# Start-up order of the adaLN weight loads, an early start for the first output-projection groups ahead of the S5 norm sums, and the position of the LRU-half squares on the scalar engine

A Trainium2 kernel in raw Bass, reviewed for correctness before it was run.

## The reference

~~~python
import math
import jax, jax.numpy as jnp
from jax import lax
import numpy as np
D_MODEL = 1024
BATCH = 1
SEQ = 1024
DEPTH = 1
DEC_BATCH = 1
DEC_SEQ = 64
PAST_LEN = 512
CHUNK = 64
D_LRU = 512
N_LRU_HEADS = 8
LRU_HEAD_DIM = D_LRU // N_LRU_HEADS
CONV_WIDTH = 4
LRU_C = 8.0
D_S5 = 512
S5_GROUP = 16
N_S5_GROUPS = D_S5 // S5_GROUP
S5_STATE = 64
D_MIX = D_LRU + D_S5
D_IN = 2 * D_LRU + D_S5
PEER_HEADS = 8
PEER_NKEYS = 128
PEER_EXPERTS = PEER_NKEYS * PEER_NKEYS
PEER_DQ = 256
PEER_TOPK = 16
PEER_BLOCK = 256
EPS = 1e-6
kernel_name = "hybrid_rglru_s5_peer_stream_step"
def rmsnorm(x, g):
    xf = x.astype(jnp.float32)
    y = xf * lax.rsqrt(jnp.mean(xf * xf, axis=-1, keepdims=True) + EPS)
    return (y * g.astype(jnp.float32)).astype(x.dtype)
def causal_conv(xa, buf, w, b):
    t = xa.shape[1]
    xp = jnp.concatenate([buf.astype(xa.dtype), xa], axis=1)
    y = b + sum(xp[:, k:k + t] * w[k] for k in range(CONV_WIDTH))
    return y, xp[:, xp.shape[1] - (CONV_WIDTH - 1):]
def _lin_combine(left, right):
    a_l, b_l = left
    a_r, b_r = right
    return a_l * a_r, a_r * b_l + b_r
def _cplx_combine(left, right):
    alr, ali, blr, bli = left
    arr, ari, brr, bri = right
    return (arr * alr - ari * ali, arr * ali + ari * alr,
            arr * blr - ari * bli + brr, arr * bli + ari * blr + bri)
def rglru(xc, h0, w_a, b_a, w_x, b_x, lam):
    f32 = jnp.float32
    bsz, t, _ = xc.shape
    xf = xc.astype(f32)
    xh = xf.reshape(bsz, t, N_LRU_HEADS, LRU_HEAD_DIM)
    r = jax.nn.sigmoid(jnp.einsum("bthi,hij->bthj", xh, w_a.astype(f32)).reshape(bsz, t, D_LRU) + b_a.astype(f32))
    i = jax.nn.sigmoid(jnp.einsum("bthi,hij->bthj", xh, w_x.astype(f32)).reshape(bsz, t, D_LRU) + b_x.astype(f32))
    log_a = -LRU_C * r * jax.nn.softplus(-lam.astype(f32))
    a = jnp.exp(log_a)
    bt = jnp.sqrt(-jnp.expm1(2.0 * log_a)) * (i * xf)
    bt = bt.at[:, 0].add(a[:, 0] * h0.astype(f32))
    _, h = lax.associative_scan(_lin_combine, (a, bt), axis=1)
    return h, h[:, -1]
def s5_scan(u, s0_re, s0_im, a_re, a_im, log_dt, b_re, b_im, c_re, c_im, d):
    f32 = jnp.float32
    bsz, t, _ = u.shape
    ug = u.astype(f32).reshape(bsz, t, N_S5_GROUPS, S5_GROUP)
    lr, li = a_re.astype(f32), a_im.astype(f32)
    dt = jnp.exp(log_dt.astype(f32))[:, None]
    mag = jnp.exp(lr * dt)
    ab_re, ab_im = mag * jnp.cos(li * dt), mag * jnp.sin(li * dt)
    den = lr * lr + li * li
    nr = ab_re - 1.0
    f_re = (nr * lr + ab_im * li) / den
    f_im = (ab_im * lr - nr * li) / den
    br, bi = b_re.astype(f32), b_im.astype(f32)
    bb_re = f_re[..., None] * br - f_im[..., None] * bi
    bb_im = f_re[..., None] * bi + f_im[..., None] * br
    bu_re = jnp.einsum("btgi,gpi->btgp", ug, bb_re)
    bu_im = jnp.einsum("btgi,gpi->btgp", ug, bb_im)
    s0r, s0i = s0_re.astype(f32), s0_im.astype(f32)
    bu_re = bu_re.at[:, 0].add(ab_re * s0r - ab_im * s0i)
    bu_im = bu_im.at[:, 0].add(ab_re * s0i + ab_im * s0r)
    a_re_t = jnp.broadcast_to(ab_re, bu_re.shape)
    a_im_t = jnp.broadcast_to(ab_im, bu_re.shape)
    _, _, s_re, s_im = lax.associative_scan(_cplx_combine, (a_re_t, a_im_t, bu_re, bu_im), axis=1)
    y = (jnp.einsum("btgp,gip->btgi", s_re, c_re.astype(f32))
         - jnp.einsum("btgp,gip->btgi", s_im, c_im.astype(f32))
         + d.astype(f32).reshape(N_S5_GROUPS, S5_GROUP) * ug)
    return y.reshape(bsz, t, D_S5), s_re[:, -1], s_im[:, -1]
def peer(h, w_q, sub_keys, u_tab, v_tab):
    bsz, t, dm = h.shape
    n = bsz * t
    n_pad = -(-n // PEER_BLOCK) * PEER_BLOCK
    hf = jnp.pad(h.reshape(n, dm), ((0, n_pad - n), (0, 0)))
    blocks = hf.reshape(n_pad // PEER_BLOCK, PEER_BLOCK, dm)
    def one_block(xb):
        q = (xb @ w_q).reshape(PEER_BLOCK, PEER_HEADS, 2, PEER_DQ // 2)
        s = jnp.einsum("nhcd,hckd->nhck", q, sub_keys).astype(jnp.float32)
        v1, i1 = lax.top_k(s[:, :, 0], PEER_TOPK)
        v2, i2 = lax.top_k(s[:, :, 1], PEER_TOPK)
        cand = (v1[..., :, None] + v2[..., None, :]).reshape(PEER_BLOCK, PEER_HEADS, PEER_TOPK * PEER_TOPK)
        cidx = (i1[..., :, None] * PEER_NKEYS + i2[..., None, :]).reshape(PEER_BLOCK, PEER_HEADS, PEER_TOPK * PEER_TOPK)
        top_s, pos = lax.top_k(cand, PEER_TOPK)
        eidx = jnp.take_along_axis(cidx, pos, axis=-1)
        gate = jax.nn.softmax(top_s, axis=-1)
        act = jax.nn.gelu(jnp.einsum("nd,nhkd->nhk", xb, u_tab[eidx]).astype(jnp.float32))
        coef = (gate * act).astype(xb.dtype)
        return jnp.einsum("nhk,nhkd->nd", coef, v_tab[eidx])
    out = lax.map(one_block, blocks).reshape(n_pad, dm)[:n]
    return out.reshape(bsz, t, dm).astype(h.dtype)
def trunk_layer(x, c, conv_buf, h0, s0_re, s0_im,
                w_ada, b_ada, norm1, norm2, w_in, conv_w, conv_b,
                lru_wa, lru_ba, lru_wx, lru_bx, lru_lam,
                s5_a_re, s5_a_im, s5_log_dt, s5_b_re, s5_b_im, s5_c_re, s5_c_im, s5_d,
                s5_w_glu, s5_b_glu, gn_lru, gn_s5, w_out,
                peer_wq, peer_keys, peer_u, peer_v):
    mod = (jax.nn.silu(c) @ w_ada + b_ada)[:, None, :]
    sh1, sc1, g1, sh2, sc2, g2 = jnp.split(mod, 6, axis=-1)
    h = rmsnorm(x, norm1) * (1.0 + sc1) + sh1
    z = h @ w_in
    xa = z[..., :D_LRU]
    ga = z[..., D_LRU:2 * D_LRU]
    us = z[..., 2 * D_LRU:]
    xc, new_conv = causal_conv(xa, conv_buf, conv_w, conv_b)
    hl, h_last = rglru(xc, h0, lru_wa, lru_ba, lru_wx, lru_bx, lru_lam)
    y_lru = (hl * jax.nn.gelu(ga.astype(jnp.float32))).astype(x.dtype)
    ys, s_re, s_im = s5_scan(us, s0_re, s0_im, s5_a_re, s5_a_im, s5_log_dt,
                             s5_b_re, s5_b_im, s5_c_re, s5_c_im, s5_d)
    gy = jax.nn.gelu(ys).astype(x.dtype)
    y_s5 = gy * jax.nn.sigmoid(gy @ s5_w_glu + s5_b_glu)
    mix = jnp.concatenate([rmsnorm(y_lru, gn_lru), rmsnorm(y_s5, gn_s5)], axis=-1) @ w_out
    x = x + g1 * mix
    h = rmsnorm(x, norm2) * (1.0 + sc2) + sh2
    x = x + g2 * peer(h, peer_wq, peer_keys, peer_u, peer_v)
    return x, new_conv, h_last, s_re, s_im
def setup_inputs(seed: int = 0) -> dict:
    key = jax.random.key(seed)
    ks = iter(jax.random.split(key, 48))
    f32 = jnp.float32
    d, L, G, P = D_MODEL, DEPTH, N_S5_GROUPS, S5_STATE
    def nrm(shape, scale):
        return jax.random.normal(next(ks), shape, f32) * scale
    x_prompt = nrm((BATCH, SEQ, d), 1.0)
    x_sample = nrm((DEC_BATCH, DEC_SEQ, d), 1.0)
    cache_conv = nrm((L, DEC_BATCH, CONV_WIDTH - 1, D_LRU), 1.0)
    state_lru = nrm((L, DEC_BATCH, D_LRU), 0.5)
    state_s5_re = nrm((L, DEC_BATCH, G, P), 0.1)
    state_s5_im = nrm((L, DEC_BATCH, G, P), 0.1)
    c_prompt = nrm((BATCH, d), 1.0)
    c_sample = nrm((DEC_BATCH, d), 1.0)
    w_ada = nrm((L, d, 6 * d), 0.5 * d ** -0.5)
    b_ada = nrm((L, 6 * d), 0.02)
    norm1 = 1.0 + nrm((L, d), 0.02)
    norm2 = 1.0 + nrm((L, d), 0.02)
    w_in = nrm((L, d, D_IN), d ** -0.5)
    conv_w = nrm((L, CONV_WIDTH, D_LRU), CONV_WIDTH ** -0.5)
    conv_b = nrm((L, D_LRU), 0.02)
    lru_wa = nrm((L, N_LRU_HEADS, LRU_HEAD_DIM, LRU_HEAD_DIM), LRU_HEAD_DIM ** -0.5)
    lru_ba = nrm((L, D_LRU), 0.02)
    lru_wx = nrm((L, N_LRU_HEADS, LRU_HEAD_DIM, LRU_HEAD_DIM), LRU_HEAD_DIM ** -0.5)
    lru_bx = nrm((L, D_LRU), 0.02)
    a_c = jax.random.uniform(next(ks), (L, D_LRU), f32, 0.9, 0.999)
    s_lam = a_c ** (1.0 / LRU_C)
    lru_lam = jnp.log(s_lam) - jnp.log1p(-s_lam)
    s5_a_re = -0.5 + nrm((L, G, P), 0.01)
    s5_a_im = jnp.pi * jnp.arange(P, dtype=f32) + nrm((L, G, P), 0.01)
    s5_log_dt = jax.random.uniform(next(ks), (L, G), f32, math.log(1e-3), math.log(1e-1))
    s5_b_re = nrm((L, G, P, S5_GROUP), (2 * S5_GROUP) ** -0.5)
    s5_b_im = nrm((L, G, P, S5_GROUP), (2 * S5_GROUP) ** -0.5)
    s5_c_re = nrm((L, G, S5_GROUP, P), P ** -0.5)
    s5_c_im = nrm((L, G, S5_GROUP, P), P ** -0.5)
    s5_d = nrm((L, D_S5), 1.0)
    s5_w_glu = nrm((L, D_S5, D_S5), D_S5 ** -0.5)
    s5_b_glu = nrm((L, D_S5), 0.02)
    gn_lru = 1.0 + nrm((L, D_LRU), 0.02)
    gn_s5 = 1.0 + nrm((L, D_S5), 0.02)
    w_out = nrm((L, D_MIX, d), D_MIX ** -0.5)
    peer_wq = nrm((L, d, PEER_HEADS * PEER_DQ), d ** -0.5)
    peer_keys = nrm((L, PEER_HEADS, 2, PEER_NKEYS, PEER_DQ // 2), (PEER_DQ // 2) ** -0.5)
    peer_u = nrm((L, PEER_EXPERTS, d), d ** -0.5)
    peer_v = nrm((L, PEER_EXPERTS, d), PEER_HEADS ** -0.5)
    norm_f = 1.0 + nrm((d,), 0.02)
    return {"x_prompt": x_prompt, "x_sample": x_sample,
            "cache_conv": cache_conv, "state_lru": state_lru,
            "state_s5_re": state_s5_re, "state_s5_im": state_s5_im,
            "c_prompt": c_prompt, "c_sample": c_sample,
            "w_ada": w_ada, "b_ada": b_ada, "norm1": norm1, "norm2": norm2,
            "w_in": w_in, "conv_w": conv_w, "conv_b": conv_b,
            "lru_wa": lru_wa, "lru_ba": lru_ba, "lru_wx": lru_wx, "lru_bx": lru_bx, "lru_lam": lru_lam,
            "s5_a_re": s5_a_re, "s5_a_im": s5_a_im, "s5_log_dt": s5_log_dt,
            "s5_b_re": s5_b_re, "s5_b_im": s5_b_im, "s5_c_re": s5_c_re, "s5_c_im": s5_c_im,
            "s5_d": s5_d, "s5_w_glu": s5_w_glu, "s5_b_glu": s5_b_glu,
            "gn_lru": gn_lru, "gn_s5": gn_s5, "w_out": w_out,
            "peer_wq": peer_wq, "peer_keys": peer_keys, "peer_u": peer_u, "peer_v": peer_v,
            "norm_f": norm_f}
def reference(x_prompt, x_sample, cache_conv, state_lru, state_s5_re, state_s5_im,
              c_prompt, c_sample,
              w_ada, b_ada, norm1, norm2, w_in, conv_w, conv_b,
              lru_wa, lru_ba, lru_wx, lru_bx, lru_lam,
              s5_a_re, s5_a_im, s5_log_dt, s5_b_re, s5_b_im, s5_c_re, s5_c_im, s5_d,
              s5_w_glu, s5_b_glu, gn_lru, gn_s5, w_out,
              peer_wq, peer_keys, peer_u, peer_v, norm_f):
    layer_params = (w_ada, b_ada, norm1, norm2, w_in, conv_w, conv_b,
                    lru_wa, lru_ba, lru_wx, lru_bx, lru_lam,
                    s5_a_re, s5_a_im, s5_log_dt, s5_b_re, s5_b_im, s5_c_re, s5_c_im, s5_d,
                    s5_w_glu, s5_b_glu, gn_lru, gn_s5, w_out,
                    peer_wq, peer_keys, peer_u, peer_v)
    def run(x, c, conv, hl, sr, si):
        convs, hs, srs, sis = [], [], [], []
        for l in range(DEPTH):
            x, nc, nh, nsr, nsi = trunk_layer(x, c, conv[l], hl[l], sr[l], si[l],
                                              *[p[l] for p in layer_params])
            convs.append(nc)
            hs.append(nh)
            srs.append(nsr)
            sis.append(nsi)
        return (rmsnorm(x, norm_f), jnp.stack(convs), jnp.stack(hs),
                jnp.stack(srs), jnp.stack(sis))
    bp = x_prompt.shape[0]
    zero_conv = jnp.zeros((DEPTH, bp, CONV_WIDTH - 1, D_LRU), x_prompt.dtype)
    zero_lru = jnp.zeros((DEPTH, bp, D_LRU), jnp.float32)
    zero_s5 = jnp.zeros((DEPTH, bp, N_S5_GROUPS, S5_STATE), jnp.float32)
    y_prompt, conv_p, lru_p, s5re_p, s5im_p = run(x_prompt, c_prompt, zero_conv, zero_lru, zero_s5, zero_s5)
    y_sample, conv_s, lru_s, s5re_s, s5im_s = run(x_sample, c_sample, cache_conv, state_lru,
                                                  state_s5_re, state_s5_im)
    return (y_prompt, y_sample, conv_p, lru_p, s5re_p, s5im_p, conv_s, lru_s, s5re_s, s5im_s)
_drawn_inputs = setup_inputs
def setup_inputs(seed=0):
    import zlib
    import numpy as np
    out = dict(_drawn_inputs(seed))
    spreads = {}
    factors = {'norm1': 2.956,
     'norm2': 7.076,
     'lru_ba': 8.0,
     'lru_bx': 8.0,
     's5_a_re': 4.589,
     's5_c_re': 3.082,
     's5_c_im': 3.017,
     's5_b_glu': 8.0,
     'gn_lru': 8.0,
     'gn_s5': 8.0,
     'norm_f': 2.713}
    for name, (base, spread) in spreads.items():
        noise = np.random.default_rng([zlib.crc32(name.encode()), seed]).standard_normal(out[name].shape)
        drawn = base * np.exp(spread * noise) if base else spread * noise
        out[name] = __import__('jax').numpy.asarray(drawn.astype(out[name].dtype))
    for name, factor in factors.items():
        out[name] = (out[name] * factor).astype(out[name].dtype)
    return out
~~~

## The kernel before

This version passed the check below.

Parts that the change does not touch are left out, as marked.

~~~python
from contextlib import ExitStack
import concourse.bass as bass
from concourse import mybir
F32 = mybir.dt.float32
F32R = mybir.dt.float32r
U32 = mybir.dt.uint32
ALU = mybir.AluOpType
ACT = mybir.ActivationFunctionType
AX = mybir.AxisListType
P = 128
DM = 1024
DK = DM // P
SEQ, DSEQ = 1024, 64
NT = SEQ + DSEQ
L = 8
NC, NCS = SEQ // L, DSEQ // L
DL = 512
ML = DL // P
DIN = 3 * DL
CW = 4
LRU_C = 8.0
G, GS, SP = 32, 16, 64
PAIRS = G // 2
HEADS, TOPK, NKEYS = 8, 16, 128
NTILE = 9
EPS = 1e-6
SLOTS = NC + 1 + NCS + 1
SFLAT = PAIRS * SLOTS
CHUNKS = [(0, 3, 384), (3, 3, 384), (6, 2, 320)]
NS = 4
NSC = NS * P
ND = NT - NSC
NB = ND // 64
DCHUNKS = [(0, 5, 320), (5, 4, 256)]
NROWS = P * P
STEPS = NS * P // 8
TWO_PI = 6.283185307179586
MAGIC = 12582912.0
NEG = -3.0e38
NLINK = 20
NCAND = 4 * 16 + 12 * 4
PACK = {}
# ... lines 43 to 49 left out
NPACK = _at
ARENA = 49936
PRM = 49936
W1 = NC + 1 + NCS
NMOD = 32
X0, HT, WZ, WU = 0, 9216, 17920, 26112
WADA = (9216, 13312, 30208, 34304)
# ... lines 57 to 60 left out
XAP, XAS, XC, GA, TT = 26112, 8832, 0, 43760, 26112
RG, IG, TG, HS, YL = 9216, 13568, 17920, 0, 17920
WGLU, MODB = 22272, (35360, 4416, 6464, 13568, 15616)
MROW, MROW0, GYT, YS5, SQ = 38400, 17920, 26112, 34848, (30464, 13568)
YLH, WOH = 9216, 0
# ... lines 66 to 68 left out
IALL, PICK, WQ, KEYS, QT, SB, WK = 17920, 21376, 27136, 31232, 33280, 35456, 37760
CAND, CW2, D1, D0 = 38016, 40320, 42624, 44928
TURN = (23296, 24320, 25344, 4608, 5632, 6656, 7680)
NTURN, TPH = 7, 14
HHI, HLO, RING, UR, UH, YSP, GATE, UVI, HROW = 0, 4608, 9216, 17408, 19456, 21504, 25600, 26112, 27136
PQ, CB, ITR = 9216, 31232, 47616
YB, WR, CBD, VR = 31232, 35840, 40448, 42752
XL, NF, JUNK4, G2L = 0, 17408, 18432, 19456
def trunk(nc, A, O):
    with ExitStack() as ctx:
        def sb(name, shape, dt=F32):
            return ctx.enter_context(nc.sbuf_tensor(name, shape, dt))
        def sem(name):
            return ctx.enter_context(nc.semaphore(name))
# ... lines 83 to 119 left out
        ps = [ctx.enter_context(nc.psum_tensor(f"ps{i}", [P, 512], F32)) for i in range(8)]
        coef = nc.dram_tensor("coef_dram", (64, P, NB, 2, 64), F32, kind="Internal").ap()
        u_table = nc.dram_tensor("u_table", (NROWS, DM), F32, kind="Internal").ap()
        k0d = nc.dram_tensor("k0_dram", (GS, 4096), F32, kind="Internal").ap()
        yd = nc.dram_tensor("y_dram", (8, GS, 4, L, W1), F32, kind="Internal").ap()
        g2d = nc.dram_tensor("g2_dram", (P, DM), F32, kind="Internal").ap()
        x1d = nc.dram_tensor("x1_dram", (P, 9216), F32, kind="Internal").ap()
# ... lines 127 to 152 left out
        def itc(a, b, n, k):
            return ar(ITR + ND * a, ND)[:, bass.ds(64 * b + n, k)]
        dots = s5c[:, 0:2, 0:8]
        acts = s5c[:, 2:4, 0:8]
# ... lines 157 to 159 left out
        def slot(n):
            return seg(ring_buf, 1024 * n, 1024)
        S = {}
        def s(name):
            if name not in S:
                S[name] = sem(name)
            return S[name]
        plan, where = [], {}
        def jobs(stage, n, who):
            for i in range(n):
                where[stage, i] = len(plan)
                plan.append(who(i) if callable(who) else who)
        jobs("biasT", 1, "dve")
        jobs("mod", 4, "act")
        jobs("modA", 1, "dve")
        jobs("h1T", 24, lambda i: "act" if i % 2 else "dve")
        jobs("us", 9, "act")
        jobs("rt", 8, "act")
# ... lines 178 to 187 left out
        jobs("rms", 1, "dve")
        jobs("mix", 36, "dve")
        jobs("h2T", 24, lambda i: "act" if i % 2 else "dve")
        n_stage = {}
        for (stage, i) in where:
# ... lines 193 to 195 left out
        def empties(upto, e):
            return sum(p == e for p in plan[:upto])
        def bank_for(pe, stage, i):
            j = where[stage, i]
            if j >= 8:
                pe.wait_ge(emptied[plan[j - 8]], empties(j - 7, plan[j - 8]))
            return ps[j % 8]
        def filled(eng, stage, i):
            j = where[stage, i]
            eng.wait_ge(bank_full, j + 1)
            return ps[j % 8]
        def stage_emptied(eng, stage, n=None):
            upto = where[stage, (n or n_stage[stage]) - 1] + 1
# ... lines 209 to 212 left out
        def group(q, e):
            return 8 * (q // 2) + 2 * e + q % 2
        def y_groups(q):
            return [2 * n + q // 6 for n in range(3 * (q % 6), min(3 * (q % 6) + 3, PAIRS))]
        ut = ar(UT_, G * W1).rearrange("p (g n) -> p g n", g=G)
        def cols(t):
            return (t * P, P) if t < 8 else (SEQ, DSEQ)
        def xn2_at(t):
            return (X1 if t < 4 else XN2) + 1024 * t
        def modulated(eng, who, stage, dst, sc, sh):
            for q in range(3):
                for j in range(8):
                    if plan[where[stage, 8 * q + j]] != who:
                        continue
                    b = filled(eng, stage, 8 * q + j)
                    width, g = (512, 0) if q < 2 else (DSEQ, 1)
                    at = NT * j + 512 * q
                    out = dst[:, at:at + width] if dst is h2_buf else ar(dst + at, width)
                    if who == "act":
                        nc.scalar.activation(out, b[:, 0:width], ACT.Identity, bias=mcol[:, sh + j, g:g + 1],
                                scale=sc[:, j, g:g + 1]).then_inc(emptied["act"], 1)
                    else:
                        nc.vector.tensor_scalar(out, b[:, 0:width], sc[:, j, g:g + 1], mcol[:, sh + j, g:g + 1],
                                                ALU.mult, ALU.add).then_inc(emptied["dve"], 1)
        @block.sync
        def _(sp):
            def load(dst, src, name, n=16):
                sp.dma_start(dst, src).then_inc(s(name), n)
            load(prm[:, :], A["pack"], "params_in")
            load(ar(BADA, P, 48), A["b_ada"][0].rearrange("(j p) -> j p", p=P), "b_ada_in")
            load(ddg, A["ddiag"], "params_in")
            def load_first(k):
                load(ar(WADA[k // 2] + 2048 * (k % 2), 2048), A["w_ada"][P * k:P * k + P, 0:2048], f"w_ada_in{min(k, 6)}")
            wi = A["w_in"].rearrange("(k p) n -> p k n", p=P)
            load_first(0)
            load_first(1)
            sp.wait_ge(s("w_ada_in0"), 16)
            load(ar(X0, 8192).rearrange("p (k d) -> p k d", k=8), A["xp"], "x_in")
            load(ar(X0 + 8192, 1024, DSEQ), A["xs"], "x_in")
            load_first(2)
            sp.wait_ge(s("x_in"), 32)
            for k in range(3, 8):
                load_first(k)
            load(ar(WU, 4096).rearrange("p (k n) -> p k n", k=8), wi[:, :, 1024:1536], "w_us_in")
            stage_emptied(sp, "us")
            for k in range(L):
                load(ar(U8_, 4096, NCS + 1).rearrange("p (g k i) -> p k g i", g=G, k=L)[1:NCS + 1, k],
                     ar(US_, 512)[8 * k:8 * k + 8, :].rearrange("p (g i) -> p g i", g=G), "u8_in")
            sp.wait_ge(s("k0_ready"), 1)
            sp.dma_start(k0d, ar(K0, 4096, GS)).then_inc(s("k0_out"), 16)
            sp.wait_ge(s("k0_out"), 16)
            load(ar(WZ, 8192).rearrange("p (k n) -> p k n", k=8), wi[:, :, 0:1024], "w_z_in")
            with nc.allow_non_contiguous_dma(reason="last rows of a channel-major buffer"):
                stage_emptied(sp, "z", 12)
                for m in range(ML):
                    sp.dma_start(O["conv_p"][:, m, :], ar(XAP + 1027 * m + 1024, 3)).then_inc(s("states_out"), 16)
                    sp.dma_start(O["conv_s"][:, m, :], ar(XAS + 67 * m + 64, 3)).then_inc(s("states_out"), 16)
            def load_mod(n):
                k, c0 = n % 8, 2048 + 2048 * (n // 8)
                load(ar(MODB[n % 5], 2048), A["w_ada"][P * k:P * k + P, c0:c0 + 2048], f"w_ada_in{n % 5}")
            sp.wait_ge(s("state_ready"), 1)
            load_mod(0)
            sp.wait_ge(s("t_zeroed"), 1)
            tv = ar(TT, 4096).rearrange("p (g n) -> p g n", g=G)
            kv = k0d.rearrange("p (g n) -> p g n", g=G)
            for j in range(L):
                load(tv[GS * j:GS * j + GS, :, GS * j:P], kv[:, :, 0:P - GS * j], "toeplitz_in")
            sp.wait_ge(bank_full, where["z", 23] + 1)
            load(ar(WGLU, 2048).rearrange("p (k n) -> p k n", k=4), A["w_glu"].rearrange("(k p) n -> p k n", p=P),
                 "w_glu_in")
            sp.wait_ge(bank_full, where["y", 11] + 1)
            sp.wait_ge(s("fin_ready"), 1)
            load_mod(1)
            load_mod(2)
            sp.wait_ge(s("yl_ready"), 1)
            for n in range(3, NMOD // 2):
                if n >= 5:
                    if (n - 5) % 8 == 7:
                        sp.wait_ge(bank_full, where["modB", (n - 5) // 2] + 1)
                    else:
                        sp.wait_ge(s("mod_done"), n - 4 - (n - 4) // 8)
                load_mod(n)
# ... lines 295 to 298 left out
            for half in range(2):
                load((w1_buf if half else wo_buf)[:, :].rearrange("p (k n) -> p k n", k=4),
                     A["w_out"][512 * half:512 * half + 512].rearrange("(k p) n -> p k n", p=P), "w_out_in")
            stage_emptied(sp, "g1")
            sp.dma_start(g2d, ar(G2B, 1024)).then_inc(s("g2_out"), 16)
# ... lines 304 to 325 left out
            def turn_table(i, first=False, last=False):
                for r in range(2 * TPH):
# ... lines 328 to 331 left out
                    b = (r + 4) % NTURN
                    if not (first and r < 3):
                        sp.wait_ge(s(f"table_out{b}"), 64 * i + 16 * ((r - 3) // NTURN) + 16)
                    load(turn_buf[b][:, :], A["ut"][bass.ds(2 * TPH * i + r + 4, 1)].rearrange("t p n -> (t p) n"),
                         f"ut_in{b}")
                    if r % TPH == TPH - 1 and not last:
                        h = r // TPH
                        sp.wait_ge(s("s_full"), 4 * i + 2 * h + 2)
# ... lines 340 to 506 left out
        def _(pe):
            mm = nc.tensor.matmul
            full = lambda ins: ins.then_inc(bank_full, 1)
            pe.wait_ge(s("csil_ready"), 1)
            cs = csil[:, :].rearrange("p (k s) -> p k s", s=2)
# ... lines 512 to 516 left out
            for k in range(8):
                pe.wait_ge(s(f"w_ada_in{min(k, 6)}"), 32 if k > 5 else 16)
                for n in range(4):
                    last = mm(banks[n][0:2, :], cs[:, k, :], ar(WADA[k // 2] + 2048 * (k % 2) + 512 * n, 512),
# ... lines 521 to 561 left out
            for q in range(8):
                b = bank_for(pe, "k0", q)
                for e in range(4):
                    g = group(q, e)
                    lo, pair = 64 * (g % 2), g // 2
                    for r in range(2):
                        last = mm(b[0:GS, P * e:P * e + P],
                                  bb[lo:lo + 64, r, GS * pair:GS * pair + GS], oc[r][lo:lo + 64, pair, 0:P],
                                  start=r == 0, stop=r == 1)
                full(last)
            stage_emptied(pe, "us")
            pe.wait_ge(s("u8_zero"), 1)
            pe.wait_ge(s("u8_in"), 16 * L)
            u8 = ar(U8_, 4096, NCS + 1).rearrange("p (g n) -> p g n", g=G)
            for q in range(11):
                b = bank_for(pe, "ug", q)
                for n, g in enumerate(range(3 * q, min(3 * q + 3, G))):
                    nc.tensor.transpose(b[:, W1 * n:W1 * n + P], ut[:, g, 0:P], ident[:, :])
                    last = nc.tensor.transpose(b[:, W1 * n + P:W1 * n + W1], u8[:, g], ident[0:NCS + 1, 0:NCS + 1])
                full(last)
            stage_emptied(pe, "rt")
            stage_emptied(pe, "ug")
            rt = ar(XR, 4096).rearrange("p (r a n) -> p r a n", r=2, a=PAIRS)
            for a in range(PAIRS):
                b = bank_for(pe, "v", a)
                for e in range(2):
                    for r in range(2):
                        last = mm(b[64 * e:64 * e + 64, W1 * r:W1 * r + W1], rt[:, r, a, 64 * e:64 * e + 64],
                                  ut[:, 2 * a + e, :], start=True, stop=True)
                full(last)
            pe.wait_ge(s("w_z_in"), 16)
            w = ar(WZ, 8192).rearrange("p (k n) -> p k n", k=8)
            for m in range(8):
                for q, (k0, nk, width) in enumerate(CHUNKS):
                    b = bank_for(pe, "z", 3 * m + q)
                    for k in range(8):
                        last = mm(b[:, 0:width], w[:, k, P * m:P * m + P], h[:, k, P * k0:P * k0 + width],
                                  start=k == 0, stop=k == 7)
                    full(last)
            for m in range(ML):
                pe.wait_ge(s("xc_ready"), 2 * (m + 1))
                for gate, name in enumerate(("wa", "wx")):
                    for q in range(3):
                        b = bank_for(pe, "gate", 6 * m + 3 * gate + q)
                        width = CHUNKS[q][2]
                        full(mm(b[:, 0:width], par(name)[:, P * m:P * m + P],
                                ar(XC + NT * m + 384 * q, width), start=True, stop=True))
            pe.wait_ge(s("toeplitz_in"), 16 * L)
# ... lines 610 to 612 left out
            for q in range(12):
                b = bank_for(pe, "y", q)
                for n, g in enumerate(y_groups(q)):
                    lo, pair = 64 * (g % 2), g // 2
                    out = b[:, W1 * n:W1 * n + W1]
                    mm(out, tt[:, g, :], ut[:, g, :], start=True, stop=False)
                    for r in range(2):
                        last = mm(out, oc[r][lo:lo + 64, pair, GS:GS + P], st[r][lo:lo + 64, pair, 0:W1],
                                  start=False, stop=r == 1)
                full(last)
            for h in range(2):
                banks = [bank_for(pe, "modB", 4 * h + n) for n in range(4)]
                for k in range(8):
                    c = 8 * h + k
                    pe.wait_ge(s(f"w_ada_in{c % 5}"), 16 * (c // 5 + 2))
                    for n in range(4):
                        last = mm(banks[n][0:2, :], cs[:, k, :], ar(MODB[c % 5] + 512 * n, 512),
                                  start=k == 0, stop=k == 7)
                        if k == 7:
                            full(last)
                    if k < 7:
                        last.then_inc(s("mod_done"), 1)
            rows_to_columns("modT", "modB", MROW, NMOD)
            stage_emptied(pe, "modT")
            for q in range(6):
                b = bank_for(pe, "g1", q)
                for n in range(4):
                    j = (16 if q < 4 else 40) + 4 * (q % 2) + n
                    g = q // 2 % 2
                    last = mm(b[:, P * n:P * n + P], mcol[:, j, g:g + 1].to_broadcast([P, P]), ident[:, :],
                              start=True, stop=True)
                full(last)
            pe.wait_ge(s("gy_in"), 16 * 8)
            pe.wait_ge(s("w_glu_in"), 16)
            w = ar(WGLU, 2048).rearrange("p (k n) -> p k n", k=4)
            def token_sums(half):
                for t in range(NTILE):
                    c0, n = cols(t)
                    last = mm(ps[where["rms", 0] % 8][0:n, 9 * half + t:9 * half + t + 1], ar(SQ[half] + c0, n),
                              ones[:, :], start=True, stop=True)
                return last
            for m in range(ML):
                if m == ML - 1:
                    bank_for(pe, "rms", 0)
                    pe.wait_ge(s("sums_ready"), 1)
                    token_sums(0)
                for q, (k0, nk, width) in enumerate(CHUNKS):
                    b = bank_for(pe, "glu", 3 * m + q)
                    for k in range(4):
                        last = mm(b[:, 0:width], w[:, k, P * m:P * m + P], ar(GYT + NT * k + P * k0, width),
                                  start=k == 0, stop=k == 3)
                    full(last)
            pe.wait_ge(s("sums_ready"), 2)
            full(token_sums(1))
            pe.wait_ge(s("halves_scaled"), 2)
            pe.wait_ge(s("w_out_in"), 32)
            pe.wait_ge(s("yl_split"), 2)
            pe.wait_ge(s("wo_split"), 2)
            w1_parts = [v[:, :].rearrange("p (k n) -> p k n", k=4) for v in (w1_hi, w1_lo)]
            ys_parts = [v[:, :].rearrange("p (k n) -> p k n", k=4) for v in (ys_hi, ys_lo)]
            w_parts = [v[:, :].rearrange("p (k n) -> p k n", k=4) for v in (wo_hi, wo_lo)]
            y_parts = [v[:, :].rearrange("p (k n) -> p k n", k=4) for v in (yl_hi, yl_lo)]
            for t in range(NTILE):
                c0, n = cols(t)
                for nh in range(2):
                    e = slice(512 * nh, 512 * nh + 512)
                    b = bank_for(pe, "mix", 4 * t + 2 * nh)
                    for k in range(4):
                        for i, (y, o) in enumerate(((0, 0), (0, 1), (1, 0))):
                            last = mm(b[0:n, :], y_parts[y][:, k, c0:c0 + n], w_parts[o][:, k, e],
                                      start=k == 0 and i == 0, stop=k == 3 and i == 2)
                    full(last)
                    b = bank_for(pe, "mix", 4 * t + 2 * nh + 1)
                    if nh == 0:
                        pe.wait_ge(s("wo_split"), 4)
                        pe.wait_ge(s("yl_split"), t + 3)
                    for k in range(4):
                        for i, (y, o) in enumerate(((0, 0), (0, 1), (1, 0))):
                            last = mm(b[0:n, :], ys_parts[y][:, k, c0:c0 + n], w1_parts[o][:, k, e],
                                      start=k == 0 and i == 0, stop=k == 3 and i == 2)
                    full(last)
            turn("h2T", 8, lambda t, j: ar(xn2_at(t) + P * j, P), lambda j: ar(xn2_at(8) + P * j, P, DSEQ),
                 "xn2_ready")
            stage_emptied(pe, "h2T")
            h2 = seg(h2_buf, 0, 8704).rearrange("p (k n) -> p k n", k=8)
            pe.wait_ge(s("keys_in"), 16)
            def turn_half(hd, r, half, first=False):
                if half == 0:
                    pe.wait_ge(s(f"ut_in{r % NTURN}"), 32 * hd + 16 * (r // NTURN) + 16)
                if not (first and r == 0):
                    pe.wait_ge(s("ut_moved"), 2 * TPH * hd + 2 * r + half - 1)
                for k in range(4):
                    last = nc.tensor.transpose(ps[6 + half][:, P * k:P * k + P],
                                               seg(turn_buf[r % NTURN], 512 * half + P * k, P), ident[:, :])
                last.then_inc(s("ut_full"), 1)
            def turn_tile(hd, r):
                for half in range(2):
                    turn_half(hd, r, half)
            def query(hd, hb, i, c, q, of=0, tiles=(), first=False):
                w = seg(wq_buf, 2048 * hb + 1024 * c, 1024).rearrange("p (k n) -> p k n", k=8)
                if c == 0 and q == 0:
                    pe.wait_ge(s(f"wq_in{hb}"), 16 * i + 16)
                k0, nk, width = CHUNKS[q]
                if not (first and c == 0):
                    pe.wait_ge(s("q_moved"), 3 * (2 * hd + c) + q - 2)
                for k in range(8):
                    last = mm(ps[q][:, 0:width], w[:, k, :], h2[:, k, P * k0:P * k0 + width],
                              start=k == 0, stop=k == 7)
                    if k == 7:
                        last.then_inc(s("q_full"), 1)
                    if tiles and k % 2:
                        turn_half(of, tiles[k // 4], k // 2 % 2, first)
            def key_scores(hd, c, first=False):
                if c == 0:
                    pe.wait_ge(s("kbuf_ready"), hd + 1)
                pe.wait_ge(s("q_moved"), 3 * (2 * hd + c) + 3)
                if not (first and c == 0):
                    pe.wait_ge(s("s_moved"), 2 * hd + c)
                for t in range(NTILE):
                    c0, n = cols(t)
                    last = mm(ps[3 + t // 4][0:n, P * (t % 4):P * (t % 4) + P], ar(QT + NT * c + c0, n),
                              kbuf[:, c, :], start=True, stop=True)
                last.then_inc(s("s_full"), 1)
# ... lines 736 to 768 left out
            for a in range(3):
                for q in range(2):
                    j = 2 * a + q
                    pe.wait_ge(s("h_rows_ready"), j + 1)
                    for t in range(4 * q, min(4 * q + 4, NTILE - NS)):
                        n = cols(NS + t)[1]
                        last = nc.tensor.transpose(ps[j][:, P * (t % 4):P * (t % 4) + n],
                                                   ar(IALL + 1152 * a + P * (NS + t), P, n), ident[0:n, 0:n])
# ... lines 777 to 779 left out
            def coef_block(b, first):
                for g in range(8):
                    pe.wait_ge(s("rows_ready"), 8 * b + g + 1)
                    if g % 2:
                        pe.wait_ge(s("i1_rows_ready"), 4 * b + g // 2 + 1)
                    if not (first and g < 4):
                        pe.wait_ge(s("c_moved"), 16 * b + 2 * g - 6)
                    for j in range(8):
# ... lines 788 to 859 left out
        def _(act):
# ... lines 861 to 880 left out
            for t in range(NTILE):
                n = cols(t)[1]
                if t:
                    act.wait_ge(s("ssq1"), t)
                av(ar(JUNK0, 1024, n), ar(X0 + 1024 * t, 1024, n), ACT.Square, accum_out=ssq[0:n, t:t + 1]).then_inc(
                    s("ssq1"), 1)
            act.wait_ge(s("mean_squares_ready"), 2)
# ... lines 888 to 893 left out
            for t in range(NTILE):
                b = filled(act, "us", t)
                n = cols(t)[1]
                if t < 8:
                    done(nc.scalar.copy(ut[:, :, 0:P].rearrange("p g (k i) -> p k g i", k=L)[:, t],
                                        b[:, :].rearrange("p (g i) -> p g i", g=G)))
                else:
                    done(nc.scalar.copy(ar(US_, 512, n), b[0:n, :]))
            for q in range(8):
# ... lines 903 to 914 left out
            for m in range(4):
                for q, (k0, nk, width) in enumerate(CHUNKS):
                    b = filled(act, "z", 3 * m + q)
                    out = ar(XAP + 1027 * m + 3, SEQ).rearrange("p (c k) -> p k c", k=L)[:, k0:k0 + nk, :]
# ... lines 919 to 924 left out
            for m in range(4):
                for q, (k0, nk, width) in enumerate(CHUNKS):
                    b = filled(act, "z", 12 + 3 * m + q)
                    out = ar(GA + NT * m, SEQ).rearrange("p (c k) -> p k c", k=L)[:, k0:k0 + nk, :]
                    last = av(out, b[:, 0:P * nk].rearrange("p (k c) -> p k c", k=nk), ACT.Gelu_apprx_tanh)
                    if q == 2:
                        out = ar(GA + NT * m + SEQ, DSEQ).rearrange("p (c k) -> p k c", k=L)
                        last = av(out, b[:, 256:320].rearrange("p (k c) -> p k c", k=L), ACT.Gelu_apprx_tanh)
                    done(last)
            for m in range(ML):
                for gate, (dst, bias) in enumerate(((RG, "ba"), (IG, "bx"))):
                    for q in range(3):
                        b = filled(act, "gate", 6 * m + 3 * gate + q)
                        width = CHUNKS[q][2]
                        last = av(ar(dst + NT * m + 384 * q, width), b[:, 0:width], ACT.Sigmoid,
                                  bias=par(bias)[:, m:m + 1])
                        done(last)
            act.wait_ge(s("lam_steps"), 3)
            act.wait_ge(emptied["act"], empties(where["gate", 23] + 1, "act"))
            for m in range(ML):
                av(ar(TG + NT * m, NT), ar(RG + NT * m, NT), ACT.Tanh, scale=lrc[:, 20 + m:21 + m]).then_inc(
                    s("tanh_ready"), 1)
            act.wait_ge(s("tanh_ready"), 4)
            for m in range(ML):
                av(ar(RG + NT * m, NT), ar(RG + NT * m, NT), ACT.Exp, scale=lrc[:, 16 + m:17 + m]).then_inc(
                    s("decay_ready"), 1)
            for m in range(ML):
                av(ar(TG + NT * m, NT), ar(TG + NT * m, NT), ACT.Sqrt).then_inc(s("root_ready"), 1)
            for q in range(12):
                b = filled(act, "y", q)
                gs = y_groups(q)
                done(av(ut[:, gs[0]:gs[-1] + 1:2, :], b[:, 0:W1 * len(gs)].rearrange("p (g n) -> p g n", n=W1),
                        ACT.Gelu_apprx_tanh))
            act.wait_ge(emptied["act"], empties(where["y", 11] + 1, "act"))
            for k in range(L):
                act.dma_start(yd.rearrange("m i j k n -> i j m k n")[:, :, :, k],
                              ut[GS * k:GS * k + GS].rearrange("p (j m) n -> p j m n", m=8)).then_inc(s("y_stored"), 16)
            act.wait_ge(s("y_stored"), 16 * L)
            gy = ar(GYT, 4352).rearrange("p (j n) -> p j n", j=4)
            yv = yd.rearrange("m i j k n -> (m i) j k n")
            with nc.allow_non_contiguous_dma(reason="eight columns of each group"):
                for j in range(4):
                    act.dma_start(gy[:, j, 0:SEQ].rearrange("p (k c) -> p k c", k=L), yv[:, j, :, 0:P]).then_inc(
                        s("gy_in"), 16)
                    act.dma_start(gy[:, j, SEQ:NT].rearrange("p (k c) -> p k c", k=L), yv[:, j, :, P + 1:W1]).then_inc(
                        s("gy_in"), 16)
            act.wait_ge(s("yl_ready"), 1)
            av(ar(SQ[0], 4352), ar(YL, 4352), ACT.Square).then_inc(s("sq_ready"), 1)
            for q in range(8):
                b = filled(act, "modB", q)
                done(nc.scalar.copy(ar(MROW + 512 * q, 512, 2), b[0:2, :]))
            for q in range(6):
                b = filled(act, "g1", q)
                done(nc.scalar.copy(ar(G1B + 512 * q if q < 4 else G2B + 512 * (q - 4), 512), b[:, :]))
            def square_of_s5(m):
                act.wait_ge(s("ys5_ready"), m + 1)
                av(ar(SQ[1] + NT * m, NT), ar(YS5 + NT * m, NT), ACT.Square).then_inc(s("sq_ready"), 1)
            for m in range(ML):
                for q, (k0, nk, width) in enumerate(CHUNKS):
                    b = filled(act, "glu", 3 * m + q)
                    done(av(ar(YS5 + NT * m + P * k0, width), b[:, 0:width], ACT.Sigmoid, bias=par("bglu")[:, m:m + 1]))
                if m:
                    square_of_s5(m - 1)
            square_of_s5(ML - 1)
            act.wait_ge(s("mean_squares_ready"), 4)
            av(ssq[:, 0:16], ssq[:, 18:34], ACT.Sqrt).then_inc(s("roots_ready"), 1)
            av(ssq[0:DSEQ, 16:18], ssq[0:DSEQ, 34:36], ACT.Sqrt).then_inc(s("roots_ready"), 1)
            for t in range(NTILE):
                n = cols(t)[1]
                act.wait_ge(s("x1_ready"), t + 1)
                if t:
                    act.wait_ge(s("ssq3"), t)
                else:
                    act.wait_ge(s("ssq1"), NTILE)
                av(ar(JUNK3, 1024, n), ar(X1 + 1024 * t, 1024, n), ACT.Square, accum_out=rms3[0:n, t:t + 1]).then_inc(
                    s("ssq3"), 1)
                if t == 5:
                    act.wait_ge(s("mean_squares_ready"), 5)
                    av(rms3[:, 20:24], rms3[:, 10:14], ACT.Sqrt).then_inc(s("roots_ready"), 1)
            act.wait_ge(s("mean_squares_ready"), 7)
            av(rms3[:, 24:28], rms3[:, 14:18], ACT.Sqrt).then_inc(s("roots_ready"), 1)
# ... lines 1006 to 1169 left out
        def _(dve):
            V = nc.vector
# ... lines 1172 to 1181 left out
            C = lambda i: s5c[:, i, :]
# ... lines 1183 to 1315 left out
            E = [ar(EE + SFLAT * r, SFLAT).rearrange("p (a n) -> p a n", a=PAIRS) for r in range(2)]
# ... lines 1317 to 1388 left out
            for m in range(ML):
# ... lines 1390 to 1404 left out
                last = tt(ct(YL + o + SEQ, DSEQ), tk(HS + o + SEQ, DSEQ), tk(GA + o + SEQ, DSEQ), ALU.mult)
            last.then_inc(s("yl_ready"), 1)
            dve.wait_ge(s("yl_ready"), 1)
            def summed(half, m):
                total = ar(SQ[half], NT)
# ... lines 1410 to 1412 left out
                else:
                    add.then_inc(s("sums_ready"), 1)
            dve.wait_ge(s("sq_ready"), 1)
            for m in range(1, ML):
                summed(0, m)
            for m in range(ML):
                last = ts(seg(yl_buf, NT * m, NT), ar(YL + NT * m, NT), par("gnl")[:, m:m + 1], None, ALU.mult)
            last.then_inc(s("halves_scaled"), 1)
            dve.wait_ge(s("halves_scaled"), 1)
            V.tensor_copy(yl_hi[:, :], yl_buf[:, :]).then_inc(s("yl_split"), 1)
            dve.wait_ge(s("yl_split"), 1)
            tt(yl_lo[:, :], yl_buf[:, :], yl_hi[:, :].bitcast(F32), ALU.subtract).then_inc(s("yl_split"), 1)
            mod_columns("modT", 16, NMOD)
            one_plus(a2, 32, "norm2", "a2_ready")
            dve.wait_ge(s("w_out_in"), 32)
            V.tensor_copy(wo_hi[:, :], wo_buf[:, :]).then_inc(s("wo_split"), 1)
            dve.wait_ge(s("wo_split"), 1)
            tt(wo_lo[:, :], wo_buf[:, :], wo_hi[:, :].bitcast(F32), ALU.subtract).then_inc(s("wo_split"), 1)
            dve.wait_ge(s("gy_in"), 16 * 8)
            for m in range(ML + 1):
                if m == 1:
                    dve.wait_ge(s("g2_out"), 16)
                    V.tensor_copy(w1_hi[:, :], w1_buf[:, :]).then_inc(s("wo_split"), 1)
                if m == 2:
                    dve.wait_ge(s("wo_split"), 3)
                    tt(w1_lo[:, :], w1_buf[:, :], w1_hi[:, :].bitcast(F32), ALU.subtract).then_inc(s("wo_split"), 1)
                if m < ML:
                    stage_emptied(dve, "glu", 3 * m + 3)
                    y = ar(YS5 + NT * m, NT)
                    tt(y, y, ar(GYT + NT * m, NT), ALU.mult).then_inc(s("ys5_ready"), 1)
                if m:
                    dve.wait_ge(s("sq_ready"), m + 1)
                    if m > 1:
                        summed(1, m - 1)
                    last = ts(seg(ys_buf, NT * (m - 1), NT), ar(YS5 + NT * (m - 1), NT),
                              par("gns")[:, m - 1:m], None, ALU.mult)
            last.then_inc(s("halves_scaled"), 1)
            b = filled(dve, "rms", 0)
            for half in range(2):
                V.tensor_copy(ssq[:, 8 * half:8 * half + 8], b[:, 9 * half:9 * half + 8])
                last = V.tensor_copy(ssq[0:DSEQ, 16 + half:17 + half], b[0:DSEQ, 9 * half + 8:9 * half + 9])
            done(last)
            dve.wait_ge(s("halves_scaled"), 2)
            stage_emptied(dve, "rms")
            rnorm(ssq[:, 0:18], ssq[:, 18:36], ssq[:, 0:18], 16, 2, DL, 2)
# ... lines 1458 to 1461 left out
            def split_tile(t):
                c0, n = cols(t)
                part = lambda v: v[:, :].rearrange("p (k n) -> p k n", k=4)[:, :, c0:c0 + n]
                link(V.tensor_copy(part(ys_hi), part(ys_buf)))
                tt(part(ys_lo), part(ys_buf), part(ys_hi).bitcast(F32), ALU.subtract).then_inc(s("yl_split"), 1)
            split_tile(0)
            split_tile(1)
            dve.wait_ge(s("x_again_in"), 32)
            stage_emptied(dve, "g1")
            for t in range(NTILE):
# ... lines 1472 to 1474 left out
                for nh in range(2):
# ... lines 1476 to 1479 left out
                    done(ts(m0, b[0:n, :], rl, None, ALU.mult))
                    dve.wait_ge(emptied["dve"], empties(where["mix", 4 * t + 2 * nh] + 1, "dve"))
                    b = filled(dve, "mix", 4 * t + 2 * nh + 1)
                    done(V.scalar_tensor_tensor(out=m0, in0=b[0:n, :], scalar=rs, in1=m0, op0=ALU.mult, op1=ALU.add))
                    dve.wait_ge(emptied["dve"], empties(where["mix", 4 * t + 2 * nh + 1] + 1, "dve"))
                    link(tt(m0, m0, ar(G1B + 1024 * g + 512 * nh, 512, n), ALU.mult))
                    last = tt(m1, m1, m0, ALU.add)
# ... lines 1487 to 1678 left out
            def add_up(t, m, first=False):
# ... lines 1680 to 1684 left out
                v = ps[4 + m % 4][:, 0:width]
                (V.tensor_copy(y, v) if first else tt(y, v, y, ALU.add)).then_inc(s("y_added"), 1)
            def u_rest(t, e):
                o = 1024 * e
# ... lines 1689 to 1797 left out
_ROWS = {"pack": (P, NPACK), "b_ada": (2, 6 * DM), "ddiag": (GS, DL), "w_ada": (DM, 6 * DM), "xp": (P, L, DM),
         "xs": (DSEQ, DM), "w_in": (DM, DIN), "w_glu": (DL, DL), "w_out": (DM, DM), "keys": (P, 2048),
         "wq": (HEADS, P, 2048), "ut": (P, P, DM), "vt": (64, P, 2048), "norm_f": (P, DM)}
_OUTS = {"yp": (P, L, DM), "ys": (DSEQ, DM), "conv_p": (P, ML, 3), "conv_s": (P, ML, 3), "fin": (P, 72)}
def kernel(**inputs):
# ... lines 1803 to 1845 left out
    for name, shape in _ROWS.items():
        arrays[f"in_{name}"] = np.ascontiguousarray(data[name])
        assert arrays[f"in_{name}"].shape == shape, (name, arrays[f"in_{name}"].shape)
        A[name] = nc.dram_tensor(f"in_{name}", shape, F32, kind="ExternalInput").ap()
    for name, shape in _OUTS.items():
        O[name] = nc.dram_tensor(f"out_{name}", shape, F32, kind="ExternalOutput").ap()
# ... lines 1852 to 1863 left out
~~~

## The change

The change fills idle time in three places. Four `w_ada` tiles are now queued before the token load, so the modulation matmuls have weights sooner. The tensor engine runs the first three k-steps of the two LRU-half `mix` groups of token tile 0 while it would otherwise wait for the S5 sums, and finishes them after `rms`. The scalar engine squares the LRU half while the `y` stores drain instead of after the `gy_in` loads are issued, so the vector engine gets `sq_ready` earlier.

~~~diff
--- before.py
+++ after.py
@@ -243,16 +243,16 @@
             load(ddg, A["ddiag"], "params_in")
             def load_first(k):
                 load(ar(WADA[k // 2] + 2048 * (k % 2), 2048), A["w_ada"][P * k:P * k + P, 0:2048], f"w_ada_in{min(k, 6)}")
             wi = A["w_in"].rearrange("(k p) n -> p k n", p=P)
-            load_first(0)
-            load_first(1)
-            sp.wait_ge(s("w_ada_in0"), 16)
+            for k in range(4):
+                load_first(k)
+            sp.wait_ge(s("w_ada_in2"), 16)
             load(ar(X0, 8192).rearrange("p (k d) -> p k d", k=8), A["xp"], "x_in")
             load(ar(X0 + 8192, 1024, DSEQ), A["xs"], "x_in")
-            load_first(2)
+            load_first(4)
             sp.wait_ge(s("x_in"), 32)
-            for k in range(3, 8):
+            for k in range(5, 8):
                 load_first(k)
             load(ar(WU, 4096).rearrange("p (k n) -> p k n", k=8), wi[:, :, 1024:1536], "w_us_in")
             stage_emptied(sp, "us")
             for k in range(L):
@@ -661,37 +661,37 @@
                     for k in range(4):
                         last = mm(b[:, 0:width], w[:, k, P * m:P * m + P], ar(GYT + NT * k + P * k0, width),
                                   start=k == 0, stop=k == 3)
                     full(last)
-            pe.wait_ge(s("sums_ready"), 2)
-            full(token_sums(1))
-            pe.wait_ge(s("halves_scaled"), 2)
-            pe.wait_ge(s("w_out_in"), 32)
-            pe.wait_ge(s("yl_split"), 2)
-            pe.wait_ge(s("wo_split"), 2)
             w1_parts = [v[:, :].rearrange("p (k n) -> p k n", k=4) for v in (w1_hi, w1_lo)]
             ys_parts = [v[:, :].rearrange("p (k n) -> p k n", k=4) for v in (ys_hi, ys_lo)]
             w_parts = [v[:, :].rearrange("p (k n) -> p k n", k=4) for v in (wo_hi, wo_lo)]
             y_parts = [v[:, :].rearrange("p (k n) -> p k n", k=4) for v in (yl_hi, yl_lo)]
+            def mixed(b, y_of, w_of, t, nh, ks):
+                c0, n = cols(t)
+                e = slice(512 * nh, 512 * nh + 512)
+                for k in ks:
+                    for i, (y, o) in enumerate(((0, 0), (0, 1), (1, 0))):
+                        last = mm(b[0:n, :], y_of[y][:, k, c0:c0 + n], w_of[o][:, k, e],
+                                  start=k == 0 and i == 0, stop=k == 3 and i == 2)
+                return last
+            pe.wait_ge(s("halves_scaled"), 1)
+            pe.wait_ge(s("w_out_in"), 32)
+            pe.wait_ge(s("yl_split"), 2)
+            pe.wait_ge(s("wo_split"), 2)
+            for nh in range(2):
+                mixed(bank_for(pe, "mix", 2 * nh), y_parts, w_parts, 0, nh, range(3))
+            pe.wait_ge(s("sums_ready"), 2)
+            full(token_sums(1))
+            pe.wait_ge(s("halves_scaled"), 2)
             for t in range(NTILE):
-                c0, n = cols(t)
                 for nh in range(2):
-                    e = slice(512 * nh, 512 * nh + 512)
-                    b = bank_for(pe, "mix", 4 * t + 2 * nh)
-                    for k in range(4):
-                        for i, (y, o) in enumerate(((0, 0), (0, 1), (1, 0))):
-                            last = mm(b[0:n, :], y_parts[y][:, k, c0:c0 + n], w_parts[o][:, k, e],
-                                      start=k == 0 and i == 0, stop=k == 3 and i == 2)
-                    full(last)
-                    b = bank_for(pe, "mix", 4 * t + 2 * nh + 1)
+                    full(mixed(bank_for(pe, "mix", 4 * t + 2 * nh), y_parts, w_parts, t, nh,
+                               range(3, 4) if t == 0 else range(4)))
                     if nh == 0:
                         pe.wait_ge(s("wo_split"), 4)
                         pe.wait_ge(s("yl_split"), t + 3)
-                    for k in range(4):
-                        for i, (y, o) in enumerate(((0, 0), (0, 1), (1, 0))):
-                            last = mm(b[0:n, :], ys_parts[y][:, k, c0:c0 + n], w1_parts[o][:, k, e],
-                                      start=k == 0 and i == 0, stop=k == 3 and i == 2)
-                    full(last)
+                    full(mixed(bank_for(pe, "mix", 4 * t + 2 * nh + 1), ys_parts, w1_parts, t, nh, range(4)))
             turn("h2T", 8, lambda t, j: ar(xn2_at(t) + P * j, P), lambda j: ar(xn2_at(8) + P * j, P, DSEQ),
                  "xn2_ready")
             stage_emptied(pe, "h2T")
             h2 = seg(h2_buf, 0, 8704).rearrange("p (k n) -> p k n", k=8)
@@ -958,8 +958,10 @@
             act.wait_ge(emptied["act"], empties(where["y", 11] + 1, "act"))
             for k in range(L):
                 act.dma_start(yd.rearrange("m i j k n -> i j m k n")[:, :, :, k],
                               ut[GS * k:GS * k + GS].rearrange("p (j m) n -> p j m n", m=8)).then_inc(s("y_stored"), 16)
+            act.wait_ge(s("yl_ready"), 1)
+            av(ar(SQ[0], 4352), ar(YL, 4352), ACT.Square).then_inc(s("sq_ready"), 1)
             act.wait_ge(s("y_stored"), 16 * L)
             gy = ar(GYT, 4352).rearrange("p (j n) -> p j n", j=4)
             yv = yd.rearrange("m i j k n -> (m i) j k n")
             with nc.allow_non_contiguous_dma(reason="eight columns of each group"):
@@ -967,10 +969,8 @@
                     act.dma_start(gy[:, j, 0:SEQ].rearrange("p (k c) -> p k c", k=L), yv[:, j, :, 0:P]).then_inc(
                         s("gy_in"), 16)
                     act.dma_start(gy[:, j, SEQ:NT].rearrange("p (k c) -> p k c", k=L), yv[:, j, :, P + 1:W1]).then_inc(
                         s("gy_in"), 16)
-            act.wait_ge(s("yl_ready"), 1)
-            av(ar(SQ[0], 4352), ar(YL, 4352), ACT.Square).then_inc(s("sq_ready"), 1)
             for q in range(8):
                 b = filled(act, "modB", q)
                 done(nc.scalar.copy(ar(MROW + 512 * q, 512, 2), b[0:2, :]))
             for q in range(6):
~~~

## The check

The check is the build for the chip, then a run in the instruction-level simulator with its race detector on. The run must end, and the outputs must be finite and agree with the reference within bounds. The ways it can end:

A. it passes
B. a data race: two accesses to the same memory (SBUF, PSUM or DRAM) that nothing orders, a PSUM bank conflict among them
C. a semaphore race: a wait that different increments can meet, or an increment or clear that is not ordered with a wait and can change what the wait sees
D. deadlock or hang: instructions wait on each other for ever, whether the build finds the cycle, the simulator stops, or the run times out
E. NaN or inf turns up in an output or on the way
F. wrong values: finite, but they differ from the reference by more than the check allows
G. a read of memory that was never written or still holds another tile's data, or an access out of bounds
H. the build refuses the kernel: no space, an operand or instruction that the hardware rules do not allow, or a check of the builder such as low-precision accumulation
I. the chip stops the program with an error

## The review, before the run

**Start-up loads: safe.** `WADA = (9216, 13312, 30208, 34304)` puts tiles 0 to 7 at 9216, 11264, 13312, 15360, 30208, 32256, 34304 and 36352, 2048 words each. The token area is 0..9216, so nothing overlaps. When `w_ada_in2` is awaited at 16, it has only one load outstanding. Tiles 6 and 7 still share a semaphore that is awaited at 32. The second round on semaphores 0..4 still waits for 32 and up.

**Early mix groups, banks.** The visible end of the plan is `rms`, then `mix`, then `h2T`, and the 12 `glu` jobs apparently come just before `rms`. Let `rms` be job J. Then `mix` 0 is J+1 and follows glu 5 in its bank, and `mix` 2 is J+3 and follows glu 7. `bank_for` waits for ACT to empty both. The `rms` bank is a third one, so the `start=True` of `token_sums(1)` clears no bits of the open groups. The Trainium skill's PSUM page limits that clearing to the written bank. The resumed k=3 has no `start` and ends with `stop`.

**Early mix groups, counts.** The two partial groups raise no `bank_full`. The increments still arrive as `rms`, `mix` 0, 1, 2, 3, so `filled` counts correctly. `halves_scaled` 1, `yl_split` 2, `wo_split` 2 and `w_out_in` 32 are all reached by DVE before its glu loop, which does not wait for `rms`. No cycle results. The operands `yl_hi/lo` and `wo_hi/lo` are covered by these waits.

**Square of the LRU half: the doubtful place.** ACT now issues eight `act.dma_start(yd..., ut[GS * k:GS * k + GS]...)` and then runs `av(ar(SQ[0], 4352), ar(YL, 4352), ACT.Square)`. Only afterwards does it execute `act.wait_ge(s("y_stored"), 16 * L)`. Before, that wait came ahead of the square. The square writes 30464..34816. The question is where `ut` (G*W1 = 32*137 = 4384 words at `UT_`) lies, since the constant is not shown.

- `ut` is live from `us` through `y`. That excludes HT (9216..17920), WZ (17920..26112), XAP/TT (26112..30220), XC (0..4352) and GA (43760..48112).
- It cannot be in 4416..8512, because `load_mod(1)` and `load_mod(2)` land there without waiting for `y_stored`. That hole is exactly 2*SFLAT = 4416 words up to XAS = 8832.
- `load_mod(0)` fills 35360..37408 after `state_ready`, while `ut` is still needed. So `ut` is in 30220..35360 or 37408..43760.
- 30464 + 4384 = 34848, which is `YS5`. Another 512 words (the size of `US_`) gives 35360, which is `MODB[0]`. Squares packed after SQ[0] would have ended at 34816, so 34848 looks like the end of `ut`.

`UT_` = 30464 is therefore very likely, and SQ[0] lies over the source of the stores. The only wait now in between is `yl_ready`, a DVE increment after the RG-LRU scan. Nothing visible ties that to the store completions. Issue on the ACT queue does not mean the DMA has read its source; the Trainium skill's DMA page makes the full semaphore count the evidence of completion. The square may overwrite gelu(y) while a store is still reading it. That is a write-after-read race, and if timing bites, wrong `gy` follows.

**Other effects of the move.** There is no deadlock: `yl_ready` needs only ACT work that precedes the `y` copies, and DVE waits for `gy_in` later. YL is only read. SQ[0] does not touch GYT (26112..30464), so the later `gy_in` loads are clear of it. Increment order of `sq_ready` is unchanged. Arithmetic and dtypes are unchanged.

Least trusted: the square placed before the `y_stored` wait.

A 9%, B 82%, C 2%, D 2%, E 0%, F 3%, G 1%, H 1%, I 0%.

Forecast: B

## The result

The version failed with a data race.

~~~text
RaceCondition: Single-core race (core 0)
WRITE(arena) without proper synchronization with prior op READ(arena) that updates y_stored to 16, but this WRITE only waited on y_stored >= 0. The prior op is SDMA packets on HWDGE queue of Activation (qActDynamicHW) engines 0,1,2,3,4,5,6,7,8,9,10,11,12,13,14,15 (#0 on engine 0).
Prior Instruction I-10702 : ACT DMACopy wait:S[banks_emptied_by_act]>=112 out=[dt.float32@y_dram_set:[[1096, 64], [70144, 8], [1, 137]]] in=[dt.float32@arena_set+30464:[[52156, 16], [137, 32], [1, 137]]] queue=qActDynamicHW mode=Copy oob_is_err=True cce_op=AluOpType.bypass single_packet=False ant_dge_precooked=False  update:S[y_stored]+=16
Current Instruction I-10711 : ACT Activation wait:S[yl_ready]>=1 out=[dt.float32@arena_set+30464:[[52156, 128], [1, 4352]]] in=[dt.float32@arena_set+17920:[[52156, 128], [1, 4352]], 0, 1, 0] func=ActivationFunctionType.Square  update:S[sq_ready]++1
~~~

## The repair

A later version passed the same check. Against the failing version:

~~~diff
--- before.py
+++ after.py
@@ -953,32 +953,36 @@
             for q in range(12):
                 b = filled(act, "y", q)
                 gs = y_groups(q)
                 done(av(ut[:, gs[0]:gs[-1] + 1:2, :], b[:, 0:W1 * len(gs)].rearrange("p (g n) -> p g n", n=W1),
                         ACT.Gelu_apprx_tanh))
             act.wait_ge(emptied["act"], empties(where["y", 11] + 1, "act"))
             for k in range(L):
                 act.dma_start(yd.rearrange("m i j k n -> i j m k n")[:, :, :, k],
                               ut[GS * k:GS * k + GS].rearrange("p (j m) n -> p j m n", m=8)).then_inc(s("y_stored"), 16)
+            def late_row(q):
+                b = filled(act, "modB", q)
+                done(nc.scalar.copy(ar(MROW + 512 * q, 512, 2), b[0:2, :]))
+            for q in range(4):
+                late_row(q)
+            act.wait_ge(s("y_stored"), 16 * L)
             act.wait_ge(s("yl_ready"), 1)
             av(ar(SQ[0], 4352), ar(YL, 4352), ACT.Square).then_inc(s("sq_ready"), 1)
-            act.wait_ge(s("y_stored"), 16 * L)
             gy = ar(GYT, 4352).rearrange("p (j n) -> p j n", j=4)
             yv = yd.rearrange("m i j k n -> (m i) j k n")
             with nc.allow_non_contiguous_dma(reason="eight columns of each group"):
                 for j in range(4):
                     act.dma_start(gy[:, j, 0:SEQ].rearrange("p (k c) -> p k c", k=L), yv[:, j, :, 0:P]).then_inc(
                         s("gy_in"), 16)
                     act.dma_start(gy[:, j, SEQ:NT].rearrange("p (k c) -> p k c", k=L), yv[:, j, :, P + 1:W1]).then_inc(
                         s("gy_in"), 16)
-            for q in range(8):
-                b = filled(act, "modB", q)
-                done(nc.scalar.copy(ar(MROW + 512 * q, 512, 2), b[0:2, :]))
+            for q in range(4, 8):
+                late_row(q)
             for q in range(6):
                 b = filled(act, "g1", q)
                 done(nc.scalar.copy(ar(G1B + 512 * q if q < 4 else G2B + 512 * (q - 4), 512), b[:, :]))
             def square_of_s5(m):
                 act.wait_ge(s("ys5_ready"), m + 1)
                 av(ar(SQ[1] + NT * m, NT), ar(YS5 + NT * m, NT), ACT.Square).then_inc(s("sq_ready"), 1)
             for m in range(ML):
                 for q, (k0, nk, width) in enumerate(CHUNKS):
                     b = filled(act, "glu", 3 * m + q)
~~~

## Which parts matter

Each of these was run through the same check:

- only the part of the repair at lines 962 to 964 (from `act.wait_ge(s("yl_ready"), 1)`) of the failing version: failed with a data race ("RaceCondition: Single-core race (core 0) / WRITE(arena) without proper synchronization with prior op WRITE(arena) which is Activation instruction #162, but this WRITE is only synchronized with Activation instructions through #153. / Prior Instruction I-10711 : ACT TensorCopy wait:S[bank_full]>=143 out=[dt.float32@arena_set+38400:[[52156, 2], [1, 512]]] in=[dt.float32@ps6_set:[[512, 2], [1, 512]]]  update:S[banks_emptied_by_act]++1")

## Why

The fault lies in these lines on the scalar engine, in this order:

`ut[GS * k:GS * k + GS].rearrange("p (j m) n -> p j m n", m=8)).then_inc(s("y_stored"), 16)`
`act.wait_ge(s("yl_ready"), 1)`
`av(ar(SQ[0], 4352), ar(YL, 4352), ACT.Square).then_inc(s("sq_ready"), 1)`
`act.wait_ge(s("y_stored"), 16 * L)`

`ut` is the source of the eight stores. The message puts it at `arena_set+30464`, as 32 groups of 137 words, so it fills 30464..34848. `SQ[0]` is also 30464, and the square writes 4352 words, 30464..34816. All but the last 32 words of `ut` are overwritten, on all 128 partitions.

The reported prior op is I-10702, a store from `arena_set+30464` over 16 partitions. It carries the wait `S[banks_emptied_by_act]>=112` and starts at partition 0, so it is the store of trip `k = 0`. It is the increment that takes `y_stored` to 16. The current op, I-10711, is the square; its only wait is `S[yl_ready]>=1`. The scalar engine has queued the stores, but nothing tells it that they have read their source. Hence "this WRITE only waited on y_stored >= 0".

Before the change, `act.wait_ge(s("y_stored"), 16 * L)` and the `gy_in` loads came ahead of the square. All eight stores were then complete when `SQ[0]` was written. The change moved the square above that wait. The vector engine raises `yl_ready` after the LRU products, and no line shown ties it to the stores.

What removes the race is the new order in the repair:

`act.wait_ge(s("y_stored"), 16 * L)`
`act.wait_ge(s("yl_ready"), 1)`
`av(ar(SQ[0], 4352), ar(YL, 4352), ACT.Square)...`

16 * 8 = 128 is the full count of all eight stores, so this orders the write after the reads. It is a cure and does not merely silence the check.

`late_row` and its split into `range(4)` and `range(4, 8)` play no part in curing it. They copy the first four `modB` rows while the stores drain; if they are taken, the early copies and the shortened loop must go in together.

The run of only the part at lines 962 to 964 shows why. That part adds `late_row(0..3)` but leaves the old `for q in range(8)` loop in place, so rows 0 to 3 are copied twice. The prior op reported there is a copy to `arena_set+38400`, which is `MROW` with q = 0, waiting `bank_full>=143`. The current op is not printed. The second copy of row 0 would explain it: same bytes, same engine, and no wait in between that covers the first copy. That is a new write-after-write race made by applying half of the repair. The run does not name the square or `y_stored`, although the reordered square comes earlier in scalar-engine order than the second copies.

The other two areas of the change, the order of the `w_ada` loads and the early `mixed` groups, stand unaltered in the version that passed. They have nothing to do with the failure.

The smallest repair is to move only the `y_stored` wait above the square and leave the `modB` loop alone (not run). The evidence does not settle whether any value was actually overwritten before a store had read it in the failing run, since the message reports the missing order and no values.

## On a chip

Harm is possible on a chip. The Trainium skill's page "DMA: Bandwidth & Descriptors" makes only the full semaphore count the evidence that a transfer is done, so a square that runs early could put squared LRU values into `y_dram` in place of gelu(y), and `gy` would be wrong without an error. Whether `yl_ready` comes soon enough for this to happen is shown by nothing here.

## The review in hindsight

The review named the cause and the letter. The step that decided it was placing `ut` without its constant: 32 * 137 = 4384 words, and "30464 + 4384 = 34848, which is `YS5`", against 34816 if the squares alone had set that boundary. It then asked what still stood between the stores and the square, found only `yl_ready`, and noted that issue on the queue does not show that a DMA has read its source.

The message confirms the address (`arena_set+30464`), the extent (32 groups of 137) and the missing wait. The review presented the address as very likely and not as certain, which was right for a constant on a line left out. Its clearing of the load order and of the early mix groups is borne out, since both remain in the version that passed.

## What to carry to other kernels

When an instruction is moved up past a semaphore wait, list everything that wait was protecting, including the source of outgoing DMAs whose memory is reused under another name. In a hand-laid arena, compute start and length of each region: here `SQ[0]` lay on `ut` although the names share nothing. When work is split off a loop and moved earlier, shorten the old loop in the same edit; the partial run failed with a write-after-write race that the doubled writes, both on one engine, would explain.
